# A change to a kernel

A Trainium2 kernel in Tile for eight cores. Each change is traced through the code before it is run; then its result is given, and at the end why.

## The inputs

From the reference program:

~~~python
D_MODEL = 2048
BATCH = 1
SEQ = 512
DEPTH = 1
MEM_LEN = 256
NORM_EPS = 1e-6
DA_HEADS = 8
DA_QK_DIM = 64
DA_V_DIM = 2 * DA_QK_DIM
DA_WIDTH = DA_HEADS * DA_V_DIM
Q_BLOCK = 128
HG_HEADS = 8
HG_DK = 128
HG_DV = 128
HG_WIDTH = HG_HEADS * HG_DV
HG_CHUNK = 64
MIX_WIDTH = DA_WIDTH + HG_WIDTH
DA_Q_COLS = DA_HEADS * 2 * DA_QK_DIM
DA_K_COLS = DA_HEADS * 2 * DA_QK_DIM
DA_V_COLS = DA_WIDTH
HG_KEY_COLS = HG_HEADS * HG_DK
HG_VAL_COLS = HG_HEADS * HG_DV
IN_SIZES = (DA_Q_COLS, DA_K_COLS, DA_V_COLS, HG_KEY_COLS, HG_KEY_COLS, HG_VAL_COLS, HG_VAL_COLS)
IN_COLS = sum(IN_SIZES)
IN_SPLITS = tuple(int(v) for v in np.cumsum(IN_SIZES)[:-1])
REL_BUCKETS = 32
REL_MAX_DIST = 128
CX_HEADS = 4
CX_HEAD_DIM = 128
CX_WIDTH = CX_HEADS * CX_HEAD_DIM
FFN_HIDDEN = ((8 * D_MODEL // 3 + 255) // 256) * 256
kernel_name = "hymba_style_diffattn_hgrn2_hybrid"
~~~

The reference program's inputs, by name, type and shape, before any split over the cores:

~~~text
x: bfloat16 [1, 512, 2048]
mem: bfloat16 [1, 256, 2048]
w_in: bfloat16 [1, 2048, 7168]
w_out: bfloat16 [1, 2048, 2048]
w_cq: bfloat16 [1, 2048, 512]
w_ckv: bfloat16 [1, 2048, 1024]
w_co: bfloat16 [1, 512, 2048]
w_ffn_in: bfloat16 [1, 2048, 11264]
w_ffn_out: bfloat16 [1, 5632, 2048]
mix_pre_g: bfloat16 [1, 2048]
mix_post_g: bfloat16 [1, 2048]
cross_pre_g: bfloat16 [1, 2048]
cross_post_g: bfloat16 [1, 2048]
mem_norm_g: bfloat16 [1, 2048]
ffn_pre_g: bfloat16 [1, 2048]
ffn_post_g: bfloat16 [1, 2048]
da_subln_g: bfloat16 [1, 128]
hg_onorm_g: bfloat16 [1, 128]
lambda_q1: bfloat16 [1, 64]
lambda_k1: bfloat16 [1, 64]
lambda_q2: bfloat16 [1, 64]
lambda_k2: bfloat16 [1, 64]
hg_lb_logits: bfloat16 [1, 1024]
rel_bias: bfloat16 [32, 8]
~~~

## The kernel

This version passes the check below.

~~~python
import numpy as np
import ml_dtypes
from concourse import mybir
import concourse.bass as bass
BF = mybir.dt.bfloat16
F32 = mybir.dt.float32
H16 = mybir.dt.float16
I16 = mybir.dt.int16
A = mybir.AluOpType
F = mybir.ActivationFunctionType
AX = mybir.AxisListType
G8 = [list(range(8))]
ALL = ("core_a", "core_b", "hbm")
NEG = -1.0e30
EPS = 1e-6
SLOT = {3: 0, 4: 1, 0: 2, 1: 3, 2: 4, 5: 5, 6: 6}
BANKS = {"pa": 4, "pm": 2, "pf": 2}
LEVELS = (64, 32, 16, 8, 4, 2, 1)
def input_shard_spec():
    return {
        "w_ckv": (None, None, ALL),
        "w_ffn_out": (None, ALL, None),
    }
def _bucket(d):
    if d < 16:
        return d
    v = 16 + int(np.float32(np.log(np.float32(d) / np.float32(16))) / np.float32(np.log(128 / 16)) * np.float32(16))
    return min(v, 31)
def _consts():
    p = np.arange(128)
    ident = np.eye(128, dtype=np.float32)
    anti = ident[::-1].copy()
    sel = np.zeros((2, 128, 32), np.float32)
    for tl in range(2):
        for q in range(128):
            sel[tl, q, 16 * tl + q % 16] = 1.0
    bfc = np.concatenate([ident, anti, sel[0], sel[1]], axis=1).astype(ml_dtypes.bfloat16)
    hfc = np.concatenate([ident, sel[0], sel[1]], axis=1).astype(np.float16)
    msum = (p[:, None] % 32 == p[None, :] % 32).astype(np.float32) / 2048.0
    msum2 = (p[:, None] % 64 == p[None, :] % 64).astype(np.float32) / 2048.0
    msum16 = (p[:, None] % 16 == p[None, :] % 16).astype(np.float32) / 2048.0
    f32c = np.concatenate([msum2, msum, msum16], axis=1)
    blob = np.concatenate([hfc.view(np.int16), bfc.view(np.int16), f32c.view(np.int16)], axis=1)
    onehot = np.zeros((33, 640), np.float32)
    for y in range(640):
        d = 511 - y
        if d >= 0:
            onehot[_bucket(d), y] = 8.0
        else:
            onehot[32, y] = 1.0
    onehot = onehot.astype(ml_dtypes.bfloat16)
    masks = np.zeros((128, 8, 128), np.int16)
    s = p[:, None]
    t = p[None, :]
    for li, b in enumerate(LEVELS):
        same = (s // (2 * b)) == (t // (2 * b))
        masks[:, li, :] = same & ((s // b) % 2 == 0) & ((t // b) % 2 == 1)
    masks[:, 7, :] = s == t
    return blob, onehot, masks
def kernel(tc, ins, outs):
    nc = tc.nc
    x = ins["x"][0]
    mem = ins["mem"][0]
    w_in = ins["w_in"][0]
    w_out = ins["w_out"][0]
    w_cq = ins["w_cq"][0]
    w_ckv = ins["w_ckv"][0]
    w_co = ins["w_co"][0]
    w_fi = ins["w_ffn_in"][0]
    w_fo = ins["w_ffn_out"][0]
    out = outs[0][0]
    blob, onehot, masks = _consts()
    d_blob = nc.inline_tensor(blob, name="c_blob")
    d_oh = nc.inline_tensor(onehot, name="c_oh")
    d_mask = nc.inline_tensor(masks, name="c_mask")
    d_v = nc.dram_tensor("bias_v", [8, 640], BF)
    d_x2 = nc.dram_tensor("x2_rows", [128, 512], F32)
    pid = nc.sync.partition_id()
    pidg = nc.gpsimd.partition_id()
    with (
        tc.sbuf_pool(name="cst", bufs=1) as cst,
        tc.sbuf_pool(name="wts", bufs=1) as wts,
        tc.sbuf_pool(name="ra", bufs=1) as ra,
        tc.sbuf_pool(name="rb", bufs=1) as rbp,
        tc.sbuf_pool(name="rx", bufs=1) as rx,
        tc.sbuf_pool(name="rw", bufs=1) as rw,
        tc.sbuf_pool(name="rh", bufs=1) as rh,
        tc.sbuf_pool(name="ry", bufs=1) as ry,
        tc.sbuf_pool(name="rz", bufs=1) as rz,
        tc.sbuf_pool(name="act", bufs=1) as act,
        tc.sbuf_pool(name="rot", bufs=2) as rot,
        tc.psum_pool(name="psum", bufs=1) as psp,
        tc.manual_schedule(engines={mybir.EngineType.SP}),
    ):
        def ps(shape, dt=F32, tag="pa"):
            return psp.tile(shape, dt, name=tag, tag=tag, bufs=BANKS[tag])
        nc.scalar.preload_act_table_set("natural_log_exp_and_others")
        epst = cst.tile([128, 1], F32, name="epst")
        nc.vector.memset(epst[:], EPS)
        qz = rh.tile([128, 7, 512], H16, name="qz", offset=0)
        kz = rh.tile([128, 7, 512], H16, name="kz", offset=7168)
        at_in = act.tile([128, 4, 128], H16, name="at_in")
        nc.vector.memset(qz[:], 0.0)
        nc.vector.memset(kz[:], 0.0)
        nc.vector.memset(at_in[:], 0.0)
        xo = rw.tile([128, 1024], BF, name="xo", offset=0)
        xsrc = x[bass.ds(pid * 64, 64), :]
        nc.sync.dma_start(out=xo[:], in_=bass.AP(xsrc.tensor, xsrc.offset, [[1024, 2], [2048, 64], [1, 1024]]))
        mo = rw.tile([128, 512], BF, name="mo", offset=2048)
        msrc = mem[bass.ds(pid * 32, 32), :]
        gmix = cst.tile([16, 128], BF, name="gmix")
        nc.scalar.dma_start(out=gmix[:], in_=ins["mix_pre_g"][0].rearrange("(k p) -> k p", p=128))
        cb = cst.tile([128, 1280], I16, name="cb")
        nc.scalar.dma_start(out=cb[:], in_=d_blob[:])
        chf = cb[:, 0:192].bitcast(H16)
        cbf = cb[:, 192:512].bitcast(BF)
        cf = cb[:, 512:1280].bitcast(F32)
        msum2, msum, msum16 = cf[:, 0:128], cf[:, 128:256], cf[:, 256:384]
        gm4 = cst.tile([4, 512], BF, name="gm4")
        nc.gpsimd.dma_start(out=gm4[:], in_=ins["mem_norm_g"][0].rearrange("(c n) -> c n", c=4))
        g48 = cst.tile([32, 128], BF, name="g48")
        for n, nm in enumerate(("cross_pre_g", "ffn_pre_g")):
            nc.gpsimd.dma_start(out=g48[16 * n : 16 * n + 16, :], in_=ins[nm][0].rearrange("(k p) -> k p", p=128))
        oh = cst.tile([33, 640], BF, name="oh")
        nc.gpsimd.dma_start(out=oh[:], in_=d_oh[:])
        rb = cst.tile([33, 8], BF, name="rb")
        nc.vector.memset(rb[32:33, :], NEG)
        nc.gpsimd.dma_start(out=rb[0:32, :], in_=ins["rel_bias"][:, :])
        lamv = cst.tile([128, 4, 64], BF, name="lamv")
        for n, nm in enumerate(("lambda_q1", "lambda_k1", "lambda_q2", "lambda_k2")):
            nc.gpsimd.dma_start(out=lamv[:, n, :], in_=ins[nm][0:1, :].broadcast_to([128, 64]))
        gv = cst.tile([128, 2, 128], BF, name="gv")
        nc.gpsimd.dma_start(out=gv[:, 0, :], in_=ins["da_subln_g"][0:1, :].broadcast_to([128, 128]))
        nc.gpsimd.dma_start(out=gv[:, 1, :], in_=ins["hg_onorm_g"][0:1, :].broadcast_to([128, 128]))
        ident = cbf[:, 0:128]
        anti = cbf[:, 128:256]
        sel = (cbf[:, 256:288], cbf[:, 288:320])
        ident16 = chf[:, 0:128]
        sel16 = (chf[:, 128:160], chf[:, 160:192])
        win = ra.tile([128, 16, 7, 128], BF, name="win", offset=0)
        wv = w_in.rearrange("(k p) (g c) -> p k g c", p=128, g=7)
        last_win = []
        def sync_dep(inst, on, cls="Sync"):
            tc.add_manual_dep(inst.ins, on.ins.name, mybir.DependencyInfo(getattr(mybir.DependencyClass, cls), mybir.DependencyReason.DATA), reason="order")
        chain = []
        def paced(inst, depth):
            if len(chain) >= depth:
                sync_dep(inst, chain[-depth])
            chain.append(inst)
        def load_win(gs):
            for k in range(0, 16, 4):
                for g in gs:
                    last_win[:] = last_win + [nc.sync.dma_start(out=win[:, k : k + 4, SLOT[g], :], in_=wv[:, k : k + 4, g, bass.ds(pid * 128, 128)])]
        load_win((3, 4))
        nc.sync.dma_start(out=mo[:], in_=bass.AP(msrc.tensor, msrc.offset, [[512, 4], [2048, 32], [1, 512]]))
        def sigmoid(dst, src):
            nc.scalar.activation(dst, src, F.Abs)
            nc.scalar.activation(dst, dst, F.Exp, scale=-1.0)
            nc.scalar.activation(dst, dst, F.Ln, bias=1.0)
            nc.vector.scalar_tensor_tensor(dst, src, 0.0, dst, A.min, A.subtract)
            nc.scalar.activation(dst, dst, F.Exp)
        def rsqrt_cols(dst, src, n, mul=1.0):
            nc.scalar.activation(dst, src, F.Ln, bias=epst[:], scale=mul)
            nc.scalar.activation(dst, dst, F.Exp, scale=-0.5)
        xst = cst.tile([128, 2], F32, name="xst")
        xjk = rw.tile([128, 1024], BF, name="xjk", offset=4096)
        nc.scalar.activation(xjk[:, 0:512], xo[:, 0:512], F.Square, accum_out=xst[:, 0:1])
        nc.vector.scalar_tensor_tensor(xjk[:, 512:1024], xo[:, 512:1024], 1.0, xo[:, 512:1024], A.mult, A.mult, accum_out=xst[:, 1:2])
        rps = ps([128, 1])
        for j in range(2):
            nc.tensor.matmul(rps[:], lhsT=msum2, rhs=xst[:, j : j + 1], start=j == 0, stop=j == 1)
        rx_ = cst.tile([128, 1], F32, name="rx_")
        rsqrt_cols(rx_[:], rps[:], 1)
        gT = cst.tile([128, 4, 16], F32, name="gT")
        gm_ps = ps([128, 16], BF)
        nc.tensor.transpose(gm_ps[:], gmix[:], ident[0:16, 0:16])
        nc.vector.tensor_copy(gT[:, 0, :], gm_ps[:])
        xh = xo[:].bitcast(H16)
        xsend = rw.tile([128, 8, 2, 64], H16, name="xsend", offset=6144)
        xT = [rbp.tile([128, 8, 512], H16, name=f"xT{q}", offset=8192 * q) for q in range(2)]
        for q in range(2):
            nc.vector.tensor_scalar(xh[:, 512 * q : 512 * q + 512], xo[:, 512 * q : 512 * q + 512], rx_[:], None, A.mult)
        for q in range(2):
            tp = ps([128, 4, 2, 64], H16)
            for kk in range(4):
                nc.tensor.transpose(tp[:, kk].rearrange("p c t -> p (c t)"), xh[:, 512 * q + 128 * kk : 512 * q + 128 * kk + 128], ident16)
            gap = gT[:, 0, :].rearrange("p (c k) -> p k c", c=2)[:, 4 * q : 4 * q + 4].unsqueeze(3).broadcast_to([128, 4, 2, 64])
            xready = nc.vector.tensor_mul(xsend[:, 4 * q : 4 * q + 4], tp[:], gap)
        with tc.collective(replica_groups=G8, stream="x", shared_outs=[xT[0][:], xT[1][:]], sems=2) as cc:
            incs = []
            for q in range(2):
                src = xsend[:, 4 * q : 4 * q + 4].rearrange("p k c t -> p (k c t)")
                incs.append(cc.remote_dma_broadcast_einops(xT[q][:], src, remote_sem=cc.sems[q], repeat="R p f -> S p R f"))
            for q in range(2):
                cc.wait_inc(cc.sems[q], incs[q], acquire=[xT[q][:]])
        gT_ps = ps([128, 48], BF)
        gm4v = gm4[:].rearrange("c (p k) -> c k p", k=4)
        for k in range(4):
            nc.tensor.transpose(gT_ps[:, 4 * k : 4 * k + 4], gm4v[:, k], ident[0:4, 0:4])
        nc.tensor.transpose(gT_ps[:, 16:48], g48[:], ident[0:32, 0:32])
        nc.vector.tensor_copy(gT[:, 1, :].rearrange("p (c k) -> p k c", c=4), gT_ps[:, 0:16].rearrange("p (k c) -> p k c", k=4))
        nc.vector.tensor_copy(gT[:, 2:4, :], gT_ps[:, 16:48].rearrange("p (a k) -> p a k", a=2))
        def xk(n):
            q, kk, c = n // 8, (n // 2) % 4, n % 2
            return 8 * c + 4 * q + kk, xT[q][:].rearrange("p R (k c t) -> p k c R t", k=4, c=2)[:, kk, c]
        load_win((0, 1))
        sync_dep(last_win[8], xready)
        vps = ps([8, 512])
        vps2 = ps([8, 128])
        nc.tensor.matmul(vps[:], lhsT=rb[:], rhs=oh[:, 0:512], start=True, stop=True)
        nc.tensor.matmul(vps2[:], lhsT=rb[:], rhs=oh[:, 512:640], start=True, stop=True)
        vsb = cst.tile([8, 640], BF, name="vsb")
        nc.vector.tensor_copy(vsb[:, 0:512], vps[:])
        nc.vector.tensor_copy(vsb[:, 512:640], vps2[:])
        nc.gpsimd.dma_start(out=d_v[:, :], in_=vsb[:])
        tr = cst.tile([128, 512], BF, name="tr")
        row = d_v[bass.ds(pidg, 1), 0:512]
        win_ap = bass.AP(row.tensor, row.offset, [[1, 128], [1, 512]])
        nc.gpsimd.dma_start(out=tr[:], in_=win_ap)
        load_win((2, 5, 6))
        mst = cst.tile([128, 1], F32, name="mst")
        nc.scalar.activation(xjk[:, 0:512], mo[:], F.Square, accum_out=mst[:])
        mps = ps([128, 1])
        nc.tensor.matmul(mps[:], lhsT=msum, rhs=mst[:], start=True, stop=True)
        rm_ = cst.tile([128, 1], F32, name="rm_")
        rsqrt_cols(rm_[:], mps[:], 1)
        mh = mo[:].bitcast(H16)
        nc.vector.tensor_scalar(mh, mo[:], rm_[:], None, A.mult)
        msend = rw.tile([128, 512], H16, name="msend", offset=8192)
        memT = rx.tile([128, 8, 512], H16, name="memT", offset=0)
        tp = ps([128, 4, 4, 32], H16, tag="pm")
        mhv = mh.rearrange("r (p k) -> r k p", k=4)
        for kk in range(4):
            nc.tensor.transpose(tp[:, kk].rearrange("p c t -> p (c t)"), mhv[:, kk], ident16)
        gap = gT[:, 1, :].rearrange("p (c k) -> p k c", c=4).unsqueeze(3).broadcast_to([128, 4, 4, 32])
        nc.vector.tensor_mul(msend[:].rearrange("p (k c t) -> p k c t", k=4, c=4), tp[:], gap)
        with tc.collective(replica_groups=G8, stream="m", shared_outs=[memT[:]], sems=1) as cc:
            inc = cc.remote_dma_broadcast_einops(memT[:], msend[:], remote_sem=cc.sems[0], repeat="R p f -> S p R f")
            mem_trigger = cc.last_trigger
            cc.wait_inc(cc.sems[0], inc, acquire=[memT[:]])
        mask = cst.tile([128, 8, 128], I16, name="mask")
        nc.sync.dma_start(out=mask[:], in_=d_mask[:])
        wckv = wts.tile([128, 16, 128], BF, name="wckv", offset=0)
        nc.sync.dma_start(out=wckv[:].rearrange("p (c k) n -> p c (k n)", c=4), in_=w_ckv.rearrange("(c p k) n -> p c (k n)", c=4, k=4))
        wo = rw.tile([128, 2, 2048], BF, name="wo", offset=16384)
        for b in range(2):
            nc.sync.dma_start(out=wo[:, b, :], in_=w_out[bass.ds(pid * 128 + 1024 * b, 128), :])
        wcq = rw.tile([128, 16, 512], BF, name="wcq", offset=0)
        for k in range(0, 16, 4):
            paced(nc.sync.dma_start(out=wcq[:, k : k + 4, :], in_=w_cq.rearrange("(k p) c -> p k c", p=128)[:, k : k + 4, :]), 3)
        xres = []
        for h in range(2):
            t = act.tile([128, 512], BF, name=f"xres{h}")
            row = x[bass.ds(pid * 16 + 256 * h, 1), :]
            for c in range(4):
                src = bass.AP(row.tensor, row.offset + 512 * c, [[128 * 2048, 2], [2048, 16], [1, 512]])
                nc.sync.dma_start(out=t[32 * c : 32 * c + 32, :], in_=src)
            xres.append(t)
        gpost = {}
        for nm in ("mix_post_g", "cross_post_g", "ffn_post_g"):
            t = cst.tile([128, 512], BF, name=nm)
            g = ins[nm][0:1, :]
            nc.sync.dma_start(out=t[:], in_=bass.AP(g.tensor, g.offset, [[512, 4], [0, 32], [1, 512]]))
            gpost[nm] = t
        qk_mm = {}
        def proj_T(g, R0=0, R1=8):
            p = ps([128, 8, 64], tag="pf")
            for n in range(16):
                k, xv = xk(n)
                mm = nc.tensor.matmul(p[:, R0:R1], lhsT=win[:, k, SLOT[g], :], rhs=xv[:, R0:R1], start=n == 0, stop=n == 15)
            qk_mm[R0 // 4] = mm
            return p[:, R0:R1].rearrange("p R t -> p (R t)")
        pf = proj_T(3)
        az = rh.tile([128, 512], F32, name="az", offset=16384)
        nc.scalar.activation(az[:], pf, F.Abs)
        nc.scalar.activation(az[:], az[:], F.Exp, scale=-1.0)
        nc.scalar.activation(az[:], az[:], F.Ln, bias=1.0)
        lf = rh.tile([128, 512], F32, name="lf", offset=18432)
        lf_op = nc.vector.scalar_tensor_tensor(lf[:], pf, 0.0, az[:], A.min, A.subtract)
        bc = rh.tile([128, 512], F32, name="bc", offset=20480)
        nc.vector.tensor_tensor_scan(bc[:], lf[:], lf[:], 0.0, A.add, A.bypass)
        nc.scalar.activation(az[:], lf[:], F.Exp)
        kh = rh.tile([128, 512], H16, name="kh", offset=22528)
        nc.vector.tensor_scalar(kh[:], az[:], -1.0, 1.0, A.mult, A.add)
        pq = proj_T(4)
        qh = rh.tile([128, 512], H16, name="qh", offset=23552)
        nc.scalar.activation(qh[:], pq, F.Copy)
        lsc = cst.tile([128, 2, 64], F32, name="lsc")
        lsum = cst.tile([128, 2], F32, name="lsum")
        for m in range(2):
            lam_op = nc.vector.scalar_tensor_tensor(lsc[:, m, :], lamv[:, 2 * m, :], 1.0, lamv[:, 2 * m + 1, :], A.mult, A.mult, accum_out=lsum[:, m : m + 1])
            sync_dep(lam_op, lf_op, "NoSync")
        lexp = cst.tile([128, 2], F32, name="lexp")
        nc.scalar.activation(lexp[:], lsum[:], F.Exp)
        nlam = cst.tile([128, 1], F32, name="nlam")
        nc.vector.tensor_sub(nlam[:], lexp[:, 1:2], lexp[:, 0:1])
        nc.vector.tensor_scalar(nlam[:], nlam[:], -0.2, None, A.add)
        gda = cst.tile([128, 128], F32, name="gda")
        lam_op = nc.vector.tensor_scalar(gda[:], gv[:, 0, :], 0.8, None, A.mult)
        ghg = cst.tile([128, 128], F32, name="ghg")
        sync_dep(lam_op, lf_op, "NoSync")
        lam_op = nc.vector.tensor_copy(ghg[:], gv[:, 1, :])
        sync_dep(lam_op, lf_op, "NoSync")
        qd = rh.tile([128, 512], H16, name="qd", offset=24576)
        kd = rh.tile([128, 512], H16, name="kd", offset=25600)
        def qk_half(h):
            for g, dst in ((0, qd), (1, kd)):
                p = proj_T(g, 4 * h, 4 * h + 4)
                nc.scalar.activation(dst[:, 256 * h : 256 * h + 256], p, F.Copy)
        vig = act.tile([128, 4, 384], H16, name="vig")
        sg = act.tile([128, 4, 128], F32, name="sg")
        def proj_tok(i):
            p = ps([128, 384], tag="pf")
            for n in range(16):
                k, xv = xk(n)
                for a in range(2):
                    mm = nc.tensor.matmul(p[64 * a : 64 * a + 64, :], lhsT=xv[:, 2 * i + a], rhs=win[:, k, 4:7, :], start=n == 0, stop=n == 15, skip_group_check=True)
                    behind(mm)
            nc.scalar.activation(vig[:, i, :], p[:], F.Copy)
        pool_ops = []
        def level_ops(b, lo, n, qdst, kdst):
            v = bc[:, lo : lo + 2 * b * n].rearrange("p (n b) -> p n b", b=2 * b)
            if b == 256:
                dd = rh.tile([128, 512], F32, name="ddx", offset=16384)
                ee = rh.tile([128, 512], F32, name="eex", offset=18432)
            else:
                dd = rot.tile([128, 256], F32, name="dd", bufs=2)
                ee = rot.tile([128, 256], F32, name="ee", bufs=2)
            dv = dd[:, 0 : 2 * b * n].rearrange("p (n b) -> p n b", b=2 * b)
            pool_ops.append(nc.gpsimd.tensor_sub(dv, v, v[:, :, b - 1 : b].broadcast_to([128, n, 2 * b])))
            ev = ee[:, 0 : 2 * b * n].rearrange("p (n b) -> p n b", b=2 * b)
            nc.scalar.activation(ev[:, :, 0:b], dv[:, :, 0:b], F.Exp, scale=-1.0)
            nc.scalar.activation(ev[:, :, b : 2 * b], dv[:, :, b : 2 * b], F.Exp)
            qv = qh[:, lo : lo + 2 * b * n].rearrange("p (n b) -> p n b", b=2 * b)
            kv = kh[:, lo : lo + 2 * b * n].rearrange("p (n b) -> p n b", b=2 * b)
            nc.vector.tensor_mul(kdst, kv[:, :, 0:b], ev[:, :, 0:b])
            nc.vector.tensor_mul(qdst, qv[:, :, b : 2 * b], ev[:, :, b : 2 * b])
        kx = act.tile([128, 3, 256], H16, name="kx")
        qx = act.tile([128, 3, 256], H16, name="qx")
        at_x = act.tile([128, 2, 128], H16, name="at_x")
        at_y = act.tile([128, 2, 256], H16, name="at_y")
        def hg_half(h):
            lo = 256 * h
            kd1 = kx[:, h, 0:128].unsqueeze(1)
            qd1 = qx[:, h, 0:128].unsqueeze(1)
            level_ops(128, lo, 1, qd1, kd1)
            for li, b in enumerate(LEVELS):
                n = 128 // b
                qv = qz[:, li, lo : lo + 256].rearrange("p (n b) -> p n b", b=2 * b)
                kv = kz[:, li, lo : lo + 256].rearrange("p (n b) -> p n b", b=2 * b)
                level_ops(b, lo, n, qv[:, :, b : 2 * b], kv[:, :, 0:b])
            px = ps([128, 128])
            behind(nc.tensor.matmul(px[:], lhsT=kx[:, h, 0:128], rhs=qx[:, h, 0:128], start=True, stop=True))
            nc.scalar.activation(at_x[:, h, :], px[:], F.Copy)
            for l2 in range(4):
                pl = ps([128, 2, 2, 128])
                for e in range(2):
                    li = 2 * l2 + e
                    for tl in range(2):
                        t0 = lo + 128 * tl
                        if li < 7:
                            ka, qa = kz[:, li, t0 : t0 + 128], qz[:, li, t0 : t0 + 128]
                        else:
                            ka, qa = kh[:, t0 : t0 + 128], qh[:, t0 : t0 + 128]
                        behind(nc.tensor.matmul(pl[:, e, tl, :], lhsT=ka, rhs=qa, start=True, stop=True, skip_group_check=True))
                for e in range(2):
                    li = 2 * l2 + e
                    nc.vector.copy_predicated(at_in[:, 2 * h : 2 * h + 2, :], mask[:, li, :].unsqueeze(1).broadcast_to([128, 2, 128]), pl[:, e])
        def hg_cross():
            level_ops(256, 0, 1, qx[:, 2, :].unsqueeze(1), kx[:, 2, :].unsqueeze(1))
            py = ps([128, 2, 256])
            for j in range(2):
                nc.tensor.matmul(py[:, j, :], lhsT=kx[:, 2, 128 * j : 128 * j + 128], rhs=qx[:, 2, :], start=True, stop=True, skip_group_check=True)
            nc.scalar.activation(at_y[:], py[:], F.Copy)
        om = [act.tile([128, 256], H16, name=f"om{i}") for i in range(4)]
        ysend = [ry.tile([128, 2048], H16, name=f"ysend{i}", offset=4096 * (i % 2)) for i in range(4)]
        yrecv = [rz.tile([128, 2048], H16, name=f"yrecv{i}", offset=4096 * (i % 2)) for i in range(4)]
        def hg_out(i):
            p = ps([128, 128])
            parts = [(at_in[:, i, :], i)]
            if i % 2 == 1:
                parts.append((at_x[:, i // 2, :], i - 1))
            if i >= 2:
                parts += [(at_y[:, j, 128 * (i - 2) : 128 * (i - 2) + 128], j) for j in range(2)]
            for n, (a, j) in enumerate(parts):
                nc.tensor.matmul(p[:], lhsT=a, rhs=vig[:, j, 128:256], start=n == 0, stop=n == len(parts) - 1)
            th = rot.tile([128, 128], F32, name="th")
            sigmoid(th[:], vig[:, i, 256:384])
            nc.gpsimd.tensor_mul(th[:], th[:], vig[:, i, 256:384])
            nc.gpsimd.tensor_mul(sg[:, i, :], th[:], ghg[:])
            s = rot.tile([128, 1], F32, name="hs")
            junk = rot.tile([128, 128], BF, name="junk")
            nc.scalar.activation(junk[:], p[:], F.Square, accum_out=s[:])
            rsqrt_cols(s[:], s[:], 1, 1.0 / 128)
            nc.vector.scalar_tensor_tensor(om[i][:, 128:256], p[:], s[:], sg[:, i, :], A.mult, A.mult)
        pms = {}
        def da_s(i):
            nk = 128 * (i + 1)
            u0 = 384 - 128 * i
            pm = []
            cs = rot.tile([128, 2], F32, name="cs")
            for m in range(2):
                p = ps([128, 512])
                q = slice(64 * m, 64 * m + 64)
                mm = nc.tensor.matmul(p[:, 0:nk], lhsT=anti, rhs=tr[:, u0:512], start=True, stop=False)
                sync_dep(mm, qk_mm[i // 2], "NoSync")
                behind(mm)
                nc.tensor.matmul(p[:, 0:nk], lhsT=qd[q, 128 * i : 128 * i + 128], rhs=kd[q, 0:nk], start=False, stop=True)
                mx = rot.tile([128, 1], F32, name="mx", bufs=4)
                nc.vector.reduce_max(mx[:], p[:, 0:nk], AX.X)
                nc.vector.tensor_scalar(mx[:], mx[:], -0.125, None, A.mult)
                e = rot.tile([128, 512], H16, name="pe", bufs=4)
                nc.scalar.activation(e[:, 0:nk], p[:, 0:nk], F.Exp, bias=mx[:], scale=0.125, accum_out=cs[:, m : m + 1])
                pm.append(e)
            nc.vector.reciprocal(cs[:], cs[:])
            nc.vector.tensor_mul(cs[:, 1:2], cs[:, 1:2], nlam[:])
            nc.vector.tensor_scalar(pm[1][:, 0:nk], pm[1][:, 0:nk], cs[:, 1:2], None, A.mult)
            nc.vector.scalar_tensor_tensor(pm[0][:, 0:nk], pm[0][:, 0:nk], cs[:, 0:1], pm[1][:, 0:nk], A.mult, A.add)
            pms[i] = pm
        def da_v(i):
            pm = pms[i]
            tp = ps([128, 4, 128], H16)
            for j in range(i + 1):
                nc.tensor.transpose(tp[:, j, :], pm[0][:, 128 * j : 128 * j + 128], ident16)
            aT = rot.tile([128, 4, 128], H16, name="aT")
            nc.vector.tensor_copy(aT[:, 0 : i + 1, :], tp[:, 0 : i + 1, :])
            po = ps([128, 128])
            for j in range(i + 1):
                nc.tensor.matmul(po[:], lhsT=aT[:, j, :], rhs=vig[:, j, 0:128], start=j == 0, stop=j == i)
            s = rot.tile([128, 1], F32, name="ds")
            junk = rot.tile([128, 128], BF, name="junk")
            nc.scalar.activation(junk[:], po[:], F.Square, accum_out=s[:])
            rsqrt_cols(s[:], s[:], 1, 1.0 / 128)
            nc.vector.scalar_tensor_tensor(om[i][:, 0:128], po[:], s[:], gda[:], A.mult, A.mult)
        def evac(n, dst, src):
            if n % 2 == 0:
                nc.vector.tensor_copy(dst, src)
            else:
                nc.scalar.activation(dst, src, F.Copy)
        triggers = []
        def send_rows(dst, src, i):
            with tc.collective(replica_groups=G8, stream=("y", i), shared_outs=[dst[:]], sems=1) as cc:
                inc = cc.remote_dma_broadcast_einops(dst[:], src[:], remote_sem=cc.sems[0], rearrange="R (S r) f -> S (R r) f", sizes={"S": 8, "R": 8})
                triggers.append(cc.last_trigger)
                cc.wait_inc(cc.sems[0], inc, acquire=[dst[:]])
        def out_proj(i):
            tp = ps([128, 2, 128], H16)
            for b in range(2):
                nc.tensor.transpose(tp[:, b, :], om[i][:, 128 * b : 128 * b + 128], ident16)
            oT = rot.tile([128, 2, 128], H16, name="oT")
            nc.vector.tensor_copy(oT[:], tp[:])
            for n in range(4):
                p = ps([128, 512])
                for b in range(2):
                    nc.tensor.matmul(p[:], lhsT=oT[:, b, :], rhs=wo[:, b, 512 * n : 512 * n + 512], start=b == 0, stop=b == 1)
                evac(n, ysend[i][:, 512 * n : 512 * n + 512], p[:])
            send_rows(yrecv[i], ysend[i], i)
        kvall = act.tile([128, 8, 256], H16, name="kvall")
        vmem = act.tile([128, 2, 512], H16, name="vmem")
        def mem_kv():
            mv = memT[:].rearrange("p R (k c t) -> p k c R t", k=4, c=4)
            p = ps([128, 8, 32], tag="pm")
            for k in range(16):
                nc.tensor.matmul(p[:], lhsT=wckv[:, k, :], rhs=mv[:, k % 4, k // 4], start=k == 0, stop=k == 15)
            kvs = act.tile([128, 256], H16, name="kvs")
            nc.scalar.activation(kvs[:], p[:].rearrange("p R t -> p (R t)"), F.Copy)
            with tc.collective(replica_groups=G8, stream="kv", shared_outs=[kvall[:]], sems=1) as cc:
                inc = cc.remote_dma_broadcast_einops(kvall[:], kvs[:], remote_sem=cc.sems[0], repeat="R p f -> S p R f")
                cc.wait_inc(cc.sems[0], inc, acquire=[kvall[:]])
        def mem_v():
            tp = ps([128, 2, 4, 128], H16, tag="pm")
            for mb in range(2):
                for hd in range(4):
                    nc.tensor.transpose(tp[:, mb, hd, :], kvall[:, 4 + hd, 128 * mb : 128 * mb + 128], ident16)
            nc.vector.tensor_copy(vmem[:], tp[:].rearrange("p m h d -> p m (h d)"))
        def row_rstd(src, nm, ms=None):
            s = rot.tile([128, 1], F32, name=nm + "s")
            junk = rot.tile([128, 512], BF, name="junk5", bufs=1)
            nc.scalar.activation(junk[:, 0 : src.shape[-1]], src, F.Square, accum_out=s[:])
            p = ps([128, 1], tag="pm")
            nc.tensor.matmul(p[:], lhsT=msum if ms is None else ms, rhs=s[:], start=True, stop=True)
            r = rot.tile([128, 1], F32, name=nm + "r")
            rsqrt_cols(r[:], p[:], 1)
            return r
        red_mm = []
        def behind(mm):
            if red_mm:
                sync_dep(mm, red_mm[0], "NoSync")
        def reduce_rows(rec, sl, after=None):
            p = ps([128, 512], tag="pm")
            for c in range(4):
                for tl in range(2):
                    mm = nc.tensor.matmul(p[32 * c : 32 * c + 32, :], lhsT=sl[tl], rhs=rec[tl][:, 512 * c : 512 * c + 512], start=tl == 0, stop=tl == 1, skip_group_check=True)
                    if after is not None:
                        sync_dep(mm, after, "NoSync")
            red_mm[:] = [mm]
            return p
        def diag(r, nm):
            d = rot.tile([128, 128], H16, name="diag", bufs=2)
            nc.vector.tensor_scalar(d[:], ident16, r, None, A.mult)
            return d
        def gained(p, gain, dt=F32, nm="yn"):
            y = rot.tile([128, 512], dt, name=nm, bufs=1)
            nc.vector.tensor_mul(y[:], p[:], gain[:])
            return y
        hsend = [act.tile([128, 512], H16, name=f"hsend{h}") for h in range(2)]
        hall = [[rh.tile([128, 8, 256], H16, name=f"hall{h}{q}", offset=8192 * h + 4096 * q) for q in range(2)] for h in range(2)]
        x2s = []
        def middle_steps(h):
            p = reduce_rows(yrecv[2 * h : 2 * h + 2], sel16, ffn_mm.get((0, 0)))
            r0 = row_rstd(p[:], f"x1_{h}")
            y = gained(p, gpost["mix_post_g"], H16, "y16")
            d0 = diag(r0[:], "d0")
            tp = ps([128, 4, 4, 32], tag="pm")
            for kk in range(4):
                dst = tp[:, kk].rearrange("p c t -> p (c t)")
                nc.tensor.matmul(dst, lhsT=xres[h][:, 128 * kk : 128 * kk + 128], rhs=ident, start=True, stop=False, skip_group_check=True)
                nc.tensor.matmul(dst, lhsT=y[:, 128 * kk : 128 * kk + 128], rhs=d0[:], start=False, stop=True, skip_group_check=True)
            h1T = rot.tile([128, 4, 4, 32], H16, name="h1T", bufs=1)
            gap = gT[:, 2, :].rearrange("p (c k) -> p k c", c=4).unsqueeze(3).broadcast_to([128, 4, 4, 32])
            nc.vector.tensor_mul(h1T[:], tp[:], gap)
            x1 = act.tile([128, 512], F32, name=f"x1_{h}")
            nc.vector.scalar_tensor_tensor(x1[:], y[:], r0[:], xres[h][:], A.mult, A.add)
            r1 = row_rstd(x1[:], f"c{h}")
            pq = ps([128, 128], tag="pm")
            for hd in range(4):
                for k in range(16):
                    nc.tensor.matmul(pq[:, 32 * hd : 32 * hd + 32], lhsT=wcq[:, k, 128 * hd : 128 * hd + 128], rhs=h1T[:, k % 4, k // 4, :], start=k == 0, stop=k == 15, skip_group_check=True)
            if h == 0:
                mem_v()
            qx_ = rot.tile([128, 128], H16, name="qxs", bufs=1)
            nc.vector.tensor_copy(qx_[:], pq[:])
            psc = ps([128, 256], tag="pm")
            for hd in range(4):
                nc.tensor.matmul(psc[32 * hd : 32 * hd + 32, :], lhsT=qx_[:, 32 * hd : 32 * hd + 32], rhs=kvall[:, hd, :], start=True, stop=True, skip_group_check=True)
            mx = rot.tile([128, 1], F32, name="cmx")
            nc.vector.reduce_max(mx[:], psc[:], AX.X)
            rs = rot.tile([128, 1], F32, name="crs")
            nc.vector.tensor_scalar(rs[:], r1[:], 128.0 ** -0.5, None, A.mult)
            nc.vector.scalar_tensor_tensor(mx[:], mx[:], -1.0, rs[:], A.mult, A.mult)
            pe = rot.tile([128, 256], H16, name="cpe", bufs=1)
            ss = rot.tile([128, 1], F32, name="css")
            nc.scalar.activation(pe[:], psc[:], F.Exp, bias=mx[:], scale=rs[:], accum_out=ss[:])
            nc.vector.reciprocal(ss[:], ss[:])
            nc.vector.tensor_scalar(pe[:], pe[:], ss[:], None, A.mult)
            tp = ps([128, 2, 128], H16, tag="pm")
            for mb in range(2):
                nc.tensor.transpose(tp[:, mb, :], pe[:, 128 * mb : 128 * mb + 128], ident16)
            pT = rot.tile([128, 2, 128], H16, name="cpT", bufs=1)
            nc.vector.tensor_copy(pT[:], tp[:])
            po = ps([128, 128], tag="pm")
            for hd in range(4):
                for mb in range(2):
                    nc.tensor.matmul(po[:, 32 * hd : 32 * hd + 32], lhsT=vmem[:, mb, 128 * hd : 128 * hd + 128], rhs=pT[:, mb, 32 * hd : 32 * hd + 32], start=mb == 0, stop=mb == 1, skip_group_check=True)
            ox = rot.tile([128, 128], H16, name="cox", bufs=1)
            nc.vector.tensor_copy(ox[:], po[:])
            py = ps([128, 512], tag="pm")
            for hd in range(4):
                for c in range(4):
                    nc.tensor.matmul(py[32 * c : 32 * c + 32, :], lhsT=ox[:, 32 * hd : 32 * hd + 32], rhs=wco[:, hd, 512 * c : 512 * c + 512], start=hd == 0, stop=hd == 3, skip_group_check=True)
            ry_ = row_rstd(py[:], f"x2_{h}")
            y = gained(py, gpost["cross_post_g"])
            x2h = rot.tile([128, 512], H16, name="x2h", bufs=1)
            nc.vector.scalar_tensor_tensor(x2h[:], y[:], ry_[:], x1[:], A.mult, A.add)
            r2 = row_rstd(x2h[:], f"f{h}")
            x2 = rh.tile([128, 512], F32, name=f"x2_{h}", offset=16384 + 2048 * h)
            nc.vector.scalar_tensor_tensor(x2[:], y[:], ry_[:], x1[:], A.mult, A.add)
            x2s.append(x2)
            d2 = diag(r2[:], "d2")
            yield
            with tc.collective(replica_groups=G8, stream=("h", h), shared_outs=[hall[h][0][:], hall[h][1][:]], sems=2) as cc:
                incs = []
                for q in range(2):
                    tp = ps([128, 2, 4, 32], tag="pm")
                    for kk in range(2):
                        c0 = 128 * (2 * q + kk)
                        nc.tensor.matmul(tp[:, kk].rearrange("p c t -> p (c t)"), lhsT=x2h[:, c0 : c0 + 128], rhs=d2[:], start=True, stop=True, skip_group_check=True)
                    gap = gT[:, 3, :].rearrange("p (c k) -> p k c", c=4)[:, 2 * q : 2 * q + 2].unsqueeze(3).broadcast_to([128, 2, 4, 32])
                    piece = hsend[h][:, 256 * q : 256 * q + 256]
                    nc.vector.tensor_mul(piece.rearrange("p (k c t) -> p k c t", k=2, c=4), tp[:], gap)
                    incs.append(cc.remote_dma_broadcast_einops(hall[h][q][:], piece, remote_sem=cc.sems[q], repeat="R p f -> S p R f"))
                for q in range(2):
                    cc.wait_inc(cc.sems[q], incs[q], acquire=[hall[h][q][:]])
        steps = {}
        def middle(h):
            if h not in steps:
                steps[h] = middle_steps(h)
            next(steps[h], None)
        hid = [(ra, wts)[h].tile([128, 6, 256], BF, name=f"hid{h}", offset=(24576, 0)[h]) for h in range(2)]
        zsend = [ry.tile([128, 2048], BF, name=f"zsend{i}", offset=4096 * (i % 2)) for i in range(4)]
        zrecv = [rz.tile([128, 2048], BF, name=f"zrecv{i}", offset=4096 * (i % 2)) for i in range(4)]
        ffn_mm = {}
        def ffn_in(h, js):
            hv = [hall[h][q][:].rearrange("p R (k c T r) -> p k c T R r", k=2, c=4, T=2) for q in range(2)]
            for j in js:
                p = ps([128, 2, 256], tag="pa")
                m = 128 if j < 5 else 64
                for u in range(2 if j < 5 else 1):
                    for n in range(16):
                        kk, c = n // 4, n % 4
                        mm = nc.tensor.matmul(p[:, u, :], lhsT=wfi[u][:, 4 * c + kk, 128 * j : 128 * j + 128], rhs=hv[kk // 2][:, kk % 2, c], start=n == 0, stop=n == 15, skip_group_check=True)
                ffn_mm[h, j] = mm
                gate = p[0:m, 0, :]
                up = p[:, 1, :] if j < 5 else p[64:128, 0, :]
                th = rot.tile([128, 256], F32, name="fth", bufs=2)
                sigmoid(th[0:m, :], gate)
                nc.vector.tensor_mul(th[0:m, :], th[0:m, :], gate)
                nc.vector.tensor_mul(hid[h][0:m, j, :], th[0:m, :], up)
        def ffn_out(h, T):
            i = 2 * h + T
            for n in range(4):
                p = ps([128, 512], tag="pa")
                for j in range(6):
                    m = 128 if j < 5 else 64
                    nc.tensor.matmul(p[:], lhsT=hid[h][0:m, j, 128 * T : 128 * T + 128], rhs=wfo[0:m, j, 512 * n : 512 * n + 512], start=j == 0, stop=j == 5)
                evac(n, zsend[i][:, 512 * n : 512 * n + 512], p[:])
            send_rows(zrecv[i], zsend[i], i)
        fin = [rh.tile([128, 8, 512], BF, name=f"fin{h}", offset=8192 * h) for h in range(1)]
        def finish(h):
            p = reduce_rows(zrecv[2 * h : 2 * h + 2], sel)
            r = row_rstd(p[:], f"z{h}")
            y = gained(p, gpost["ffn_post_g"])
            o = act.tile([128, 512], BF, name=f"x3_{h}")
            nc.vector.scalar_tensor_tensor(o[:], y[:], r[:], x2s[h][:], A.mult, A.add)
            with tc.collective(replica_groups=G8, stream=("f", h), shared_outs=[fin[h][:]], sems=1) as cc:
                inc = cc.remote_dma_broadcast_einops(fin[h][:], o[:], remote_sem=cc.sems[0], repeat="R p f -> S p R f")
                cc.wait_inc(cc.sems[0], inc, acquire=[fin[h][:]])
            for c in range(4):
                for tl in range(2):
                    r0 = 256 * h + 128 * tl
                    dst = out[r0 : r0 + 128, 512 * c : 512 * c + 512].rearrange("(R r) f -> r R f", r=16)
                    eng = nc.sync if (c + tl) % 2 == 0 else nc.scalar
                    eng.dma_start(out=dst, in_=fin[h][32 * c + 16 * tl : 32 * c + 16 * tl + 16, :, :])
        gp8 = cst.tile([128, 256], BF, name="gp8")
        g = ins["ffn_post_g"][0:1, :]
        nc.gpsimd.dma_start(out=gp8[:], in_=bass.AP(g.tensor, g.offset, [[256, 8], [0, 16], [1, 256]]))
        x2p = []
        finT = [rh.tile([128, 8, 256], BF, name=f"finT{T}", offset=8192 + 4096 * T) for T in range(2)]
        def x2_eighths():
            nc.gpsimd.dma_start(out=d_x2[:, :], in_=x2s[1][:])
            for T in range(2):
                x2p.append(rx.tile([128, 256], F32, name=f"x2p{T}", offset=1024 * T))
                for c in range(4):
                    src = bass.AP(d_x2, (32 * c + 16 * T) * 512, [[256, 2], [512, 16], [1, 256]])
                    nc.gpsimd.dma_start(out=x2p[T][32 * c : 32 * c + 32, :], in_=src)
        def finish_tile(T):
            p = ps([128, 256], tag="pm")
            for c in range(4):
                for a in range(2):
                    c0 = 256 * (2 * c + a)
                    nc.tensor.matmul(p[32 * c : 32 * c + 32, :], lhsT=sel[a], rhs=zrecv[2 + T][:, c0 : c0 + 256], start=a == 0, stop=a == 1, skip_group_check=True)
            r = row_rstd(p[:], f"zt{T}", msum16)
            y = rot.tile([128, 256], F32, name="yt", bufs=1)
            nc.vector.tensor_mul(y[:], p[:], gp8[:])
            o = rx.tile([128, 256], BF, name=f"x3t{T}", offset=2048 + 512 * T)
            nc.vector.scalar_tensor_tensor(o[:], y[:], r[:], x2p[T][:], A.mult, A.add)
            with tc.collective(replica_groups=G8, stream=("t", T), shared_outs=[finT[T][:]], sems=1) as cc:
                inc = cc.remote_dma_broadcast_einops(finT[T][:], o[:], remote_sem=cc.sems[0], repeat="R p f -> S p R f")
                cc.wait_inc(cc.sems[0], inc, acquire=[finT[T][:]])
            for c in range(8):
                r0 = 256 + 128 * T
                dst = out[r0 : r0 + 128, 256 * c : 256 * c + 256].rearrange("(R r) f -> r R f", r=16)
                eng = nc.sync if c % 2 == 0 else nc.scalar
                eng.dma_start(out=dst, in_=finT[T][16 * c : 16 * c + 16, :, :])
        def _w(f, n):
            def g(*a):
                with nc.named_scope(n + '_'.join(str(q)[:2] for q in a)):
                    return f(*a)
            return g
        qk_half = _w(qk_half, 'qk_half')
        da_s = _w(da_s, 'da_s')
        da_v = _w(da_v, 'da_v')
        proj_tok = _w(proj_tok, 'proj_tok')
        hg_half = _w(hg_half, 'hg_half')
        hg_cross = _w(hg_cross, 'hg_cross')
        hg_out = _w(hg_out, 'hg_out')
        out_proj = _w(out_proj, 'out_proj')
        mem_kv = _w(mem_kv, 'mem_kv')
        x2_eighths = _w(x2_eighths, 'x2_eighths')
        middle = _w(middle, 'middle')
        finish_tile = _w(finish_tile, 'finish_tile')
        ffn_in = _w(ffn_in, 'ffn_in')
        ffn_out = _w(ffn_out, 'ffn_out')
        finish = _w(finish, 'finish')
        qk_half(0)
        da_s(0)
        da_s(1)
        proj_tok(0)
        hg_half(0)
        proj_tok(1)
        sync_dep(mem_trigger, pool_ops[7], "NoSync")
        da_v(0)
        da_v(1)
        hg_out(0)
        hg_out(1)
        out_proj(0)
        out_proj(1)
        qk_half(1)
        mem_kv()
        wco = rx.tile([128, 4, 2048], BF, name="wco", offset=0)
        for k in range(4):
            ld = nc.sync.dma_start(out=wco[:, k, :], in_=w_co[128 * k : 128 * k + 128, :])
            if k == 0:
                sync_dep(ld, triggers[1])
            paced(ld, 3)
        proj_tok(2)
        hg_cross()
        middle(0)
        proj_tok(3)
        wfg = ra.tile([128, 16, 768], BF, name="wfg", offset=0)
        wfu = rbp.tile([128, 16, 704], BF, name="wfu", offset=0)
        wfi = (wfg, wfu)
        hg_half(1)
        middle(0)
        da_s(2)
        da_s(3)
        da_v(2)
        da_v(3)
        hg_out(2)
        hg_out(3)
        out_proj(2)
        out_proj(3)
        fv = w_fi.rearrange("(k p) c -> p k c", p=128)
        for c0, cn, kn in ((0, 256, 8), (256, 448, 4)):
            for u in range(2):
                for k in range(0, 16, kn):
                    src = fv[:, k : k + kn, bass.ds(pid * 704 + 5632 * u + c0, cn)]
                    paced(nc.sync.dma_start(out=wfi[u][:, k : k + kn, c0 : c0 + cn], in_=src), 3)
        nc.gpsimd.tensor_copy(wfg[:, :, 704:768], wfu[:, :, 640:704])
        ffn_in(0, (0,))
        middle(1)
        middle(1)
        x2_eighths()
        wfo = rw.tile([128, 6, 2048], BF, name="wfo", offset=0)
        for j in range(5):
            paced(nc.sync.dma_start(out=wfo[:, j, :], in_=w_fo[128 * j : 128 * j + 128, :]), 3)
        nc.sync.dma_start(out=wfo[0:64, 5, :], in_=w_fo[640:704, :])
        ffn_in(0, range(1, 6))
        ffn_out(0, 0)
        ffn_out(0, 1)
        finish(0)
        ffn_in(1, range(6))
        ffn_out(1, 0)
        ffn_out(1, 1)
        finish_tile(0)
        finish_tile(1)
~~~

## The check

Each version is built for the chip and then run in the instruction-level simulator with its race detector on. The run must end, and the outputs must be finite and agree with the reference within bounds. A version can fail by a data race, a semaphore race, a deadlock, NaN or inf, wrong values, a read of memory that it has not written, or a refusal by the build. The simulator fills memory that was never written with NaN and refuses most reads of bytes that still belong to an earlier tile. Tile gives a tile its slot at its first write; tiles of one tag take their slots in the order in which the code first writes them, while other ready work may be reordered; a deadlock over slots is found when the kernel is built.

## Change 1, to the kernel above

~~~diff
--- before.py
+++ after.py
@@ -468,10 +468,10 @@
                 inc = cc.remote_dma_broadcast_einops(kvall[:], kvs[:], remote_sem=cc.sems[0], repeat="R p f -> S p R f")
                 cc.wait_inc(cc.sems[0], inc, acquire=[kvall[:]])
         def mem_v():
-            tp = ps([128, 2, 4, 128], H16, tag="pm")
+            tp = ps([128, 2, 4, 128], H16, tag="pf")
             for mb in range(2):
                 for hd in range(4):
-                    nc.tensor.transpose(tp[:, mb, hd, :], kvall[:, 4 + hd, 128 * mb : 128 * mb + 128], ident16)
+                    behind(nc.tensor.transpose(tp[:, mb, hd, :], kvall[:, 4 + hd, 128 * mb : 128 * mb + 128], ident16))
             nc.vector.tensor_copy(vmem[:], tp[:].rearrange("p m h d -> p m (h d)"))
         def row_rstd(src, nm, ms=None):
             s = rot.tile([128, 1], F32, name=nm + "s")
@@ -522,12 +522,11 @@
             x1 = act.tile([128, 512], F32, name=f"x1_{h}")
             nc.vector.scalar_tensor_tensor(x1[:], y[:], r0[:], xres[h][:], A.mult, A.add)
             r1 = row_rstd(x1[:], f"c{h}")
+            yield
             pq = ps([128, 128], tag="pm")
             for hd in range(4):
                 for k in range(16):
                     nc.tensor.matmul(pq[:, 32 * hd : 32 * hd + 32], lhsT=wcq[:, k, 128 * hd : 128 * hd + 128], rhs=h1T[:, k % 4, k // 4, :], start=k == 0, stop=k == 15, skip_group_check=True)
-            if h == 0:
-                mem_v()
             qx_ = rot.tile([128, 128], H16, name="qxs", bufs=1)
             nc.vector.tensor_copy(qx_[:], pq[:])
             psc = ps([128, 256], tag="pm")
@@ -706,14 +705,16 @@
         proj_tok(2)
         hg_cross()
         middle(0)
+        mem_v()
+        middle(0)
+        da_s(2)
+        da_s(3)
         proj_tok(3)
         wfg = ra.tile([128, 16, 768], BF, name="wfg", offset=0)
         wfu = rbp.tile([128, 16, 704], BF, name="wfu", offset=0)
         wfi = (wfg, wfu)
         hg_half(1)
         middle(0)
-        da_s(2)
-        da_s(3)
         da_v(2)
         da_v(3)
         hg_out(2)
@@ -730,6 +731,7 @@
         ffn_in(0, (0,))
         middle(1)
         middle(1)
+        middle(1)
         x2_eighths()
         wfo = rw.tile([128, 6, 2048], BF, name="wfo", offset=0)
         for j in range(5):
~~~

### Trace

1. The hunks, in order.
 - `mem_v`: its `tp` moves from tag "pm" (2 banks) to "pf" (2 banks), and each transpose is wrapped in `behind(...)`.
 - `middle_steps`: a new `yield` after `r1`; the inner `mem_v()` call is removed.
 - Main order: `mem_v()` and an extra `middle(0)` after the first; `da_s(2)`, `da_s(3)` move ahead of `proj_tok(3)` and `hg_half(1)`.
 - `middle(1)` is called three times.

2. Shape and legality of the new `tp`. 2·4·128 fp16 is 1024 elements, 2048 bytes, exactly one bank. The output dtype equals that of `kvall`, and each transpose writes 128 contiguous elements at an even start, so the Trainium skill's pairwise-word rule for 2-byte transposes gives each element its own address. The DVE copy takes one PSUM input and writes SBUF. Legal.

3. Does `behind` exist and find a target? `red_mm` and `behind` are set up before the main sequence. `mem_v()` runs after the first `middle(0)`, whose `reduce_rows` did `red_mm[:] = [mm]`. The edge goes from that matmul to each transpose, both on PE, with NoSync. No data rests on it: kvall is ordered by `cc.wait_inc(..., acquire=[kvall[:]])`. The printed code never uses a transpose's returned value elsewhere; the other instruction calls return an object with `.ins`, and a transpose is a matmul form. A small unseen point.

4. Slots of "pf". Order of first writes: `qk_half(1)` two tiles, `proj_tok(2)`, `mem_v`, `proj_tok(3)`. With two slots, mem_v takes the one freed by the second qk_half copy, and proj_tok(3) the one freed by proj_tok(2)'s ACT copy. Could mem_v block something it needs? It needs kvall and the reduce matmul. kvall comes from `mem_kv`, whose tile is "pm" and precedes the reduce; the reduce needs yrecv[0] and [1], from out_proj(0), (1). None needs proj_tok(3). No cycle.

5. Slots of "pm" in the middle. Without mem_v the order is reduce, rstd, tp, rstd, pq, psc, tp, po, py, and so on. Each is evacuated by DVE or ACT before the slot two places later is needed. pq is copied to `qx_` before psc is read. No tile is held across the new yield: the rstd tile is consumed by `rsqrt_cols`.

6. Values alive across the new yield: r1, x1, h1T. Their names are "c0r", "x1_0" and "h1T"; h1T has one buffer and its next writer is middle(1). Nothing called between (`mem_v`) touches those tags. For h=1 nothing is called between.

7. Generator counts. There are now two yields, thus three segments. h=0: the first call ends after r1, the second after d2, the third (after `hg_half(1)`) runs the hall collective. h=1: three consecutive calls. Thus `x2s` has two entries before `x2_eighths`, and both hall collectives are issued. Counts agree.

8. Who writes vmem before its read? `po` lies in segment 2; mem_v is called before it, so the write is traced first and the read waits on it.

9. The moved da_s. Reads: qd, kd, tr, nlam. `qk_half(1)` wrote the upper halves earlier, and `qk_mm[1]` exists (R0=4 gives index 1). "pe" has 4 buffers: da_s(2) and da_s(3) write four tiles over those of da_s(0), (1), last read by da_s(0), (1) or da_v(0), (1), already traced. The next pe writer does not exist. "cs" and "mx" (2 and 4 buffers) are finished within each da_s.

10. Slots of "pa". Order: hg_cross py, four da_s tiles, then hg_half(1). da_s waits behind the reduce matmul; the pa tiles ahead of it (out_proj, hg_cross) do not. Can the reduce wait for a later pa tile? It needs only sends 0 and 1. No cycle.

11. Overlaid SBUF. x2_0 at rh 16384 covers ddx; ddx's last reads are in hg_cross, traced before segment 2. hall[0] at 0..8192 covers qz and the start of kz; its collective is still traced after hg_half(1). qd and kd at 24576..26624 are touched by neither. wfu over xT is still declared and loaded after proj_tok(3).

12. Other orders. `pool_ops[7]` and `triggers[1]` keep their indices; the SP DMA order is unchanged. middle(1)'s reduce still takes `ffn_mm.get((0, 0))`, as ffn_in(0,(0,)) comes before its first call.

13. Nothing found fails. The riskiest new access is the mem_v transposes into a "pf" bank, closed by the slot order of step 4 and the acquire on kvall. The remaining doubt is the returned transpose and scheduling not printed. The forecast is a pass.

Verdict before the run: it passes the check (chance of passing: 90 in 100).

### Result

The version passed the check.

## Why change 1 passed

A near version read memory that it had not written, or went out of bounds:

~~~text
concourse.bass_interp.WorkerFailure: Worker process crashed during simulation: 1 (exit code 1), 3 (exit code 1), 5 (exit code 1), 6 (exit code 1), 7 (exit code 1), 8 (exit code 1)
Worker 1 raised RuntimeError: Attempt to read data for sbuf tensor vmem_386 (id: 75) accessed memory that's uninitialized
(The other workers' errors are in this exception's `raised`, and on stderr.)
~~~

From that version to this one:

~~~diff
--- before.py
+++ after.py
@@ -523,4 +523,5 @@
             nc.vector.scalar_tensor_tensor(x1[:], y[:], r0[:], xres[h][:], A.mult, A.add)
             r1 = row_rstd(x1[:], f"c{h}")
+            yield
             pq = ps([128, 128], tag="pm")
             for hd in range(4):
@@ -705,7 +706,8 @@
         hg_cross()
         middle(0)
+        mem_v()
+        middle(0)
         da_s(2)
         da_s(3)
-        mem_v()
         proj_tok(3)
         wfg = ra.tile([128, 16, 768], BF, name="wfg", offset=0)
@@ -730,4 +732,5 @@
         middle(1)
         middle(1)
+        middle(1)
         x2_eighths()
         wfo = rw.tile([128, 6, 2048], BF, name="wfo", offset=0)
~~~

The riskiest place is `vmem`, which is filled only in `mem_v()` and read by the `po` matmuls inside `middle_steps` (`lhsT=vmem[:, mb, 128 * hd : 128 * hd + 128]`). Once the inner `if h == 0: mem_v()` is removed, the generator no longer guarantees the write; the call order in the main body must. The new `yield` after `r1` ends the first `middle(0)` before `pq`. The body then calls `mem_v()` and only then `middle(0)` again, so the copy into `vmem` is issued before `po`, and Tile orders that matmul after it.

The near version has no such `yield`. Its one early `middle(0)` runs on through `po` to the yield after `d2`, while `mem_v()` comes after `da_s(3)`. The read is thus traced with no earlier writer, which fits the message: `sbuf tensor vmem_386` "accessed memory that's uninitialized". The message does not name the reading instruction; `po` is the only reader in the code.

The deciding rule comes from the language: Tile tracks dependencies from accesses in traced order, so a write issued later cannot feed an earlier read. In the kernel before the change, the inner `mem_v()` call, placed before `po`, gave the same protection.

On a chip. No chip run of this version is shown, and a pass in the simulator leaves that open.

The trace in hindsight. The forecast was right. Step 8 decided it: `po` is in segment 2 and `mem_v()` is called before that segment; step 7's count of two yields and three segments supports it. Step 3 rested on a guess, that `nc.tensor.transpose` returns an object with `.ins` that `behind` can use; the build accepted it, so that doubt is settled. Steps 4 and 10 argued that no slot cycle arises in "pf" and "pa"; the run ended, so none did. Step 13 named the bank used by the transposes as the riskiest access, while the near version shows the order of `vmem` to be the fragile point, which step 8 had already closed.

To carry over. When a helper that fills a buffer is moved out of a generator into the main body, find which segment between yields reads the buffer, and check that the helper is called before the `next` that runs that segment.
